# A change to a kernel

A Trainium2 kernel in raw Bass. Each change is traced through the code before it is run; then its result is given, and at the end why.

## The inputs

From the reference program:

~~~python
D_MODEL = 1024
BATCH = 1
SEQ = 512
DEPTH = 1
HEAD_DIM = 64
ROPE_THETA = 10000.0
RMS_EPS = 1e-6
NEG_BIG = -1e30
SWA_HEADS = 8
SWA_KV_HEADS = 2
SWA_WINDOW = 128
SWA_BLOCK = 128
NSA_HEADS = 8
NSA_KV_HEADS = 2
CMP_LEN = 32
CMP_STRIDE = 16
CMP_HIDDEN = 256
SEL_BLOCK = 64
SEL_TOPN = 16
SEL_QCHUNK = 64
NSA_WINDOW = 512
NSA_BLOCK = 128
NSA_N_GATES = 3
KV_W = HEAD_DIM * SWA_KV_HEADS
NKV_W = HEAD_DIM * NSA_KV_HEADS
SPLIT_SIZES = (
    SWA_HEADS * HEAD_DIM, KV_W, KV_W,
    NSA_HEADS * HEAD_DIM,
    NKV_W, NKV_W, NKV_W, NKV_W, NKV_W, NKV_W,
    NSA_HEADS * NSA_N_GATES,
)
IN_WIDTH = sum(SPLIT_SIZES)
MIX_WIDTH = (SWA_HEADS + NSA_HEADS) * HEAD_DIM
PEER_HEADS = 8
N_KEYS = 128
N_EXPERTS = N_KEYS * N_KEYS
PEER_QDIM = 256
PEER_TOPK = 16
PEER_CHUNK = 128
kernel_name = "hymba_swa_sink_nsa_peer_block"
_drawn_inputs = setup_inputs
def setup_inputs(seed: int = 0) -> dict:
    key = jax.random.key(seed)
    ks = jax.random.split(key, 20)
    f32 = jnp.float32
    nrm = lambda k, shape, scale: jax.random.normal(k, shape, f32) * scale
    L = DEPTH
    return {
        "x": nrm(ks[0], (BATCH, SEQ, D_MODEL), 1.0),
        "positions": jnp.broadcast_to(jnp.arange(SEQ, dtype=jnp.int32)[None, :], (BATCH, SEQ)),
        "norm_attn": 1.0 + nrm(ks[1], (L, D_MODEL), 0.02),
        "w_in": nrm(ks[2], (L, D_MODEL, IN_WIDTH), D_MODEL ** -0.5),
        "attn_sinks": nrm(ks[3], (L, SWA_HEADS), 0.5),
        "cmp_k_pos": nrm(ks[4], (L, CMP_LEN, HEAD_DIM), 0.1),
        "cmp_k_w1": nrm(ks[5], (L, CMP_LEN * HEAD_DIM, CMP_HIDDEN), (CMP_LEN * HEAD_DIM) ** -0.5),
        "cmp_k_w2": nrm(ks[6], (L, CMP_HIDDEN, HEAD_DIM), CMP_HIDDEN ** -0.5),
        "cmp_v_pos": nrm(ks[7], (L, CMP_LEN, HEAD_DIM), 0.1),
        "cmp_v_w1": nrm(ks[8], (L, CMP_LEN * HEAD_DIM, CMP_HIDDEN), (CMP_LEN * HEAD_DIM) ** -0.5),
        "cmp_v_w2": nrm(ks[9], (L, CMP_HIDDEN, HEAD_DIM), CMP_HIDDEN ** -0.5),
        "w_out": nrm(ks[10], (L, MIX_WIDTH, D_MODEL), MIX_WIDTH ** -0.5),
        "norm_ffn": 1.0 + nrm(ks[11], (L, D_MODEL), 0.02),
        "peer_w_query": nrm(ks[12], (L, D_MODEL, PEER_HEADS * PEER_QDIM), D_MODEL ** -0.5),
        "peer_sub_keys_1": nrm(ks[13], (L, N_KEYS, PEER_QDIM // 2), (PEER_QDIM // 2) ** -0.5),
        "peer_sub_keys_2": nrm(ks[14], (L, N_KEYS, PEER_QDIM // 2), (PEER_QDIM // 2) ** -0.5),
        "peer_expert_down": nrm(ks[15], (L, N_EXPERTS, D_MODEL), D_MODEL ** -0.5),
        "peer_expert_up": nrm(ks[16], (L, N_EXPERTS, D_MODEL), 0.5),
        "norm_f": 1.0 + nrm(ks[17], (D_MODEL,), 0.02),
    }
def setup_inputs(seed=0):
    import zlib
    import numpy as np
    out = dict(_drawn_inputs(seed))
    spreads = {}
    factors = {'norm_attn': 2.812,
     'attn_sinks': 18.427,
     'cmp_k_pos': 4.063,
     'norm_f': 8.254,
     'cmp_v_pos': 3.284,
     'norm_ffn': 3.609}
    for name, (base, spread) in spreads.items():
        noise = np.random.default_rng([zlib.crc32(name.encode()), seed]).standard_normal(out[name].shape)
        drawn = base * np.exp(spread * noise) if base else spread * noise
        out[name] = __import__('jax').numpy.asarray(drawn.astype(out[name].dtype))
    for name, factor in factors.items():
        out[name] = (out[name] * factor).astype(out[name].dtype)
    return out
~~~

## The kernel

This version passes the check below. Parts that the changes do not touch are left out, as marked.

~~~python
import concourse.bass as bass
from concourse import mybir
from concourse.alu_op_type import AluOpType as ALU
import numpy as np
F32, F32R, BF16 = mybir.dt.float32, mybir.dt.float32r, mybir.dt.bfloat16
U32, I32 = mybir.dt.uint32, mybir.dt.int32
ACT = mybir.ActivationFunctionType
X_AXIS = mybir.AxisListType.X
P = 128
T, D = 512, 1024
KC, TB = D // P, T // P
DH, HALF = 64, 32
HEADS, GROUPS = 8, 2
HPG = HEADS // GROUPS
COLS = 512
N_GATES = 3 * HEADS
CMP_LEN, CMP_STRIDE, CMP_HIDDEN = 32, 16, 256
NC = (T - CMP_LEN) // CMP_STRIDE + 1
LP = CMP_LEN // 2
CP = NC + 1
PH, NK, TOPK = 8, 128, 16
NEG = -1e30
EPS = 1e-6
TILES_IN, TILES_OUT, TILES_Q = 4, 2, 4
TILES = TILES_IN + TILES_OUT + TILES_Q
GC = 8
NG = NK // GC
GB = 4
NGB = NK // GB
TG = 32
NTG = T // TG
PSTEP = 4
DR = 4
E_REST = 2 * PH
E_SLOTS = E_REST + 6
E_GATES = E_REST + 10
E_LAST = E_GATES + NTG
NE = E_LAST + 6
POOL_KEYS = {4: 0, 6: 1, 9: 2, 11: 3, 13: 4, 15: 5, 18: 6, 20: 7}
NSUB = NE // GB
G0 = NE // GC
TWO_PI = 2.0 * np.pi
PI_A = 6.28125
PI_B = float(np.float32(np.round((TWO_PI - PI_A) * 2.0 ** 19) / 2.0 ** 19))
PI_C = float(np.float32(TWO_PI - PI_A - PI_B))
ROUND = 1.5 * 2.0 ** 23
PI_CLAMP = float(np.nextafter(np.float32(np.pi), np.float32(0)))
SWA, SEL, WIN = range(3)
UNITS = [(qb, br, h) for qb in range(TB) for br in (SWA, SEL, WIN) for h in range(HEADS)]
K_OF = {SWA: 0, SEL: 2, WIN: 3}
STEP_QB = 3 * HEADS
def width(qb, br):
    return min(qb + 1, 2) * P if br == SWA else (qb + 1) * P
def tile_used(i):
    if i < TILES_IN:
        return "pj_done", TB * (i + 1)
    if i < TILES_IN + TILES_OUT:
        return "wo_ps", TB * (i - TILES_IN + 1)
    return "q_ps", 4 * (i - TILES_IN - TILES_OUT + 1)
def banks_before(g):
    return (g - G0) * 8 + NSUB * 8
def f32(ap):
    return ap.bitcast(F32)
def build(nc, x, pos, params, consts, consts_b, wts, wgate, w1, w2, subkeys, normf, down, up, y):
    at = [16512]
    def size(shape, dt):
        return int(np.prod(shape[1:])) * (2 if dt == BF16 else 4)
    def place(name, shape, dt, offset):
        return nc.alloc_sbuf_tensor_at(name, shape, dt, offset=offset)
    def sb(name, shape, dt=F32):
        t = place(name, shape, dt, at[0])
        at[0] += (size(shape, dt) + 31) // 32 * 32
        return t
# ... lines 74 to 93 left out
    nt = sb("nt", [P, TB])
    base = at[0]
    w_raw = [sb(f"w_raw{i}", [P, KC, COLS]) for i in range(2)]
    w_lo = [place(f"w_lo{i}", [P, KC, COLS], F32R, base + i * 16384) for i in range(2)]
    w_hi = [sb(f"w_hi{i}", [P, KC, COLS], F32R) for i in range(2)]
    q_g1 = place("q_g1", [P, 2, HPG, T], F32, base + 16384)
    after_w = at[0]
    xs = sb("xs", [P, TB, D])
    mixed = xs
# ... lines 103 to 107 left out
    gexp = sb("gexp", [P, TB, N_GATES])
    stage = at[0]
    cos2 = sb("cos2", [P, TB, 2, HALF])
    sin2 = sb("sin2", [P, TB, 2, HALF])
# ... lines 112 to 114 left out
    red2 = sb("red2", [P, TB, HALF])
    scratch = at[0]
    rp_c = [sb(f"rp_c{i}", [P, COLS]) for i in range(2)]
    rp_s = [sb(f"rp_s{i}", [P, COLS]) for i in range(2)]
    roped = [sb(f"roped{i}", [P, COLS]) for i in range(2)]
    wg_at = at[0]
    wg_raw = sb("wg_raw", [P, KC, N_GATES])
    wg_lo = place("wg_lo", [P, KC, N_GATES], F32R, wg_at)
# ... lines 123 to 126 left out
    gexp_T = place("gexp_T", [N_GATES, T], F32, scratch + 10 * 1024)
    end_proj = at[0]
    at[0] = stage
    pr = [sb(f"pr{i}", [P, COLS]) for i in range(3)]
    pt = [sb(f"pt{i}", [P, COLS]) for i in range(3)]
    o_tmp = sb("o_tmp", [P, COLS])
    c_sc = sb("c_sc", [P, TB, HEADS, CP])
    c_pT = sb("c_pT", [P, GROUPS, P])
    assert at[0] <= end_proj
    at[0] = end_proj
    hid_T = [sb(f"hid_T{i}", [GROUPS * NC, CMP_HIDDEN]) for i in range(2)]
    hid = sb("hid", [P, GROUPS * 2, CP])
# ... lines 139 to 148 left out
    c_sum = sb("c_sum", [P, TB, HEADS])
    c_coef = sb("c_coef", [P, TB, HEADS])
    assert at[0] <= 229368, at[0]
    at[0] = after_w
    cand = sb("cand", [P, TB, TOPK, TOPK])
    candw = sb("candw", [P, TB, TOPK * TOPK])
    hit_0 = [sb(f"hit0{s}", [P, TB, TOPK, TOPK]) for s in range(2)]
    assert at[0] == after_w + 16384
    q_sb = [sb(f"q_sb{i}", [P, T]) for i in range(2)]
    sk = sb("sk", [P, 2, NK])
    work = [sb(f"work{i}", [P, TB, NK]) for i in range(2)]
    tv = [[sb(f"tv{r}{s}", [P, TB, TOPK]) for s in range(2)] for r in range(2)]
    ti = [[sb(f"ti{r}{s}", [P, TB, TOPK], U32) for s in range(2)] for r in range(2)]
    tif = [[sb(f"tif{r}{s}", [P, TB, TOPK]) for s in range(2)] for r in range(2)]
    posn = sb("posn", [P, TB, TOPK], U32)
    pab = [[sb(f"pab{r}{s}", [P, TB, TOPK], U32) for s in range(2)] for r in range(2)]
    hit = [hit_0, [sb(f"hit1{s}", [P, TB, TOPK, TOPK]) for s in range(2)]]
    sl_r = [sb(f"sl_r{i}", [P, T]) for i in range(2)]
    score = sb("score", [P, TB, PH, TOPK])
    key = [sb(f"key{s}", [P, TB, PH, TOPK]) for s in range(2)]
    g_sum = sb("g_sum", [P, TB, PH])
    at[0] = slots = max(at[0], base + 11 * NK * TG * 2 + 2 * NGB * TG * GB * 4)
    sl_key = [sb(f"sl_key{s}", [P, T], BF16) for s in range(2)]
    sl_g = [sb(f"sl_g{i}", [P, T], BF16) for i in range(3)]
    assert at[0] <= 229368, at[0]
    tail = (229368 - 7 * 4096) // 32 * 32
    assert at[0] <= tail, (at[0], tail)
    at[0] = tail
    f_raw = [sb(f"f_raw{i}", [P, KC, P]) for i in range(2)]
    f_lo = [sb(f"f_lo{i}", [P, KC, P], F32R) for i in range(2)]
    f_hi = [sb(f"f_hi{i}", [P, KC, P], F32R) for i in range(2)]
    f_act = [sb(f"f_act{i}", [P, T]) for i in range(2)]
    at[0] = base
    iota_k = sb("iota_k", [P, NK, TG], BF16)
    oh = [[sb(f"oh{r}{i}", [P, NK, TG], BF16) for i in range(2)] for r in range(2)]
    gp = [[sb(f"gp{r}{i}", [P, NK, TG], BF16) for i in range(3)] for r in range(2)]
    ev = [sb(f"ev{i}", [P, NGB, TG, GB]) for i in range(2)]
    assert at[0] <= slots, (at[0], slots)
    at[0] = base
    d_raw = sb("d_raw", [P, DR, KC, P])
    d_lo = place("d_lo", [P, DR, KC, P], F32R, base)
    d_hi = sb("d_hi", [P, 2, KC, P], F32R)
    u_raw = sb("u_raw", [P, DR, D])
    u_hi = sb("u_hi", [P, GC, D], F32R)
    u_lo = sb("u_lo", [P, GC, D], F32R)
    w_e_hi = sb("w_e_hi", [P, GC, T], F32R)
    w_e_lo = sb("w_e_lo", [P, GC, T], F32R)
    a_early = place("a_early", [P, GC, T], F32, base)
    g_early = place("g_early", [P, T, GB], F32, base + DR * D * 4)
    g_sb = sb("g_sb", [P, 2, T, GB])
    a_sb = sb("a_sb", [P, 2, T])
    assert at[0] <= 229368, at[0]
    nf = place("nf", [P, D], F32, base)
    junk = place("junk", [P, D], F32, after_w + 16384)
    gates_dram = nc.dram_tensor("gates_dram", (P, NTG, NGB, TG * GB), F32, kind="Internal").ap()
    act_dram = nc.dram_tensor("act_dram", (NE, P, T), F32, kind="Internal").ap()
    bank = [nc.alloc_psum_tensor(f"bank{i}", [P, 512], F32) for i in range(8)]
    sems = {}
    def S(name):
        if name not in sems:
            sems[name] = nc.alloc_semaphore(name)
        return sems[name]
    x_v = x.rearrange("(b p) d -> b p d", p=P)
    y_v = y.rearrange("(b p) d -> b p d", p=P)
    with nc.Block() as block:
        @block.sync
        def _(sp):
# ... lines 216 to 220 left out
            sp.dma_start(posi[:], pos).then_inc(S("const_loaded"), 16)
            sp.dma_start(cstb[:], consts_b[:, 0:384]).then_inc(S("const_loaded"), 16)
            sp.dma_start(wg_raw[:], wgate.rearrange("p (k c) -> p k c", k=KC)).then_inc(S("wg_loaded"), 16)
            def early_down(f, r):
                if not (isinstance(f, int) and f < 2):
                    sp.wait_ge(S("f_lo_done"), f - 1)
                sp.dma_start(f_raw[r][:], down[bass.ts(f, 1)].rearrange("o p (k e) -> p (o k) e", k=KC))\
                    .then_inc(S(f"f_loaded{r}"), 16)
            for i in range(TILES_IN + TILES_OUT + 2):
# ... lines 230 to 234 left out
                w_i = wts[i].rearrange("p (k c) -> p k c", k=KC)
                if i == 0:
                    sp.dma_start(w_raw[0][:, 0:KC // 2], w_i[:, 0:KC // 2]).then_inc(S("w0_loaded"), 16)
                    sp.dma_start(w_raw[0][:, KC // 2:], w_i[:, KC // 2:]).then_inc(S("w_loaded0"), 16)
                else:
                    sp.dma_start(w_raw[i % 2][:], w_i).then_inc(S(f"w_loaded{i % 2}"), 16)
                if i == TILES_IN + TILES_OUT:
                    sp.wait_ge(S("mixed_done"), 1)
                    sp.dma_start(sk[:], subkeys.rearrange("p (s k) -> p s k", s=2)).then_inc(S("sk_loaded"), 16)
            for f in range(E_GATES + 1):
                if f == 0:
                    sp.wait_ge(S("mixed_done"), 1)
                early_down(f, f % 2)
                if f in (4, 8):
                    i = TILES - 2 + (f == 8)
                    used, count = tile_used(i - 2)
                    sp.wait_ge(S(used), count)
                    sp.dma_start(w_raw[i % 2][:], wts[i].rearrange("p (k c) -> p k c", k=KC))\
                      .then_inc(S(f"w_loaded{i % 2}"), 16)
                if f == E_REST + 1:
                    sp.wait_ge(S("q_ps"), 2 * PH)
                    sp.dma_start(iota_k[:], consts_b[:, 384:384 + NK * TG].rearrange("p (k t) -> p k t", t=TG))\
                      .then_inc(S("iota_loaded"), 16)
            with sp.Fori(0, NTG // 2) as o:
                for r in range(2):
                    i = o * 2 + r
                    early_down(i + E_GATES + 1, 1 - r)
            def early_up(n, c):
                if n >= 1:
                    sp.wait_ge(S("u_lo_done"), (n - 1) * GB + c + 1)
                sp.dma_start(u_raw[:, c], up[n * GB + c]).then_inc(S(f"us_loaded{c}"), 16)
            def early_acts(n):
                h = slice(n % 2 * GB, n % 2 * GB + GB)
                if n >= 2:
                    sp.wait_ge(S("w_done"), (n - 1) * GB)
                sp.dma_start(a_early[:, h], act_dram[n * GB:(n + 1) * GB].rearrange("e p t -> p e t"))\
                  .then_inc(S(f"as_loaded{n % 2}"), 16)
                if n == 0:
                    for r in range(2):
                        sp.wait_ge(S(f"ev_stored{r}"), 16 * (NTG // 2))
                else:
                    sp.wait_ge(S("w_done"), n * GB)
                sp.dma_start(g_early[:].rearrange("p (i t) k -> p i (t k)", i=NTG), gates_dram[:, :, n])\
                  .then_inc(S("gs_loaded"), 16)
            sp.wait_ge(S("gate_mm"), NTG * (TG // PSTEP))
            for n in range(2):
                for c in range(GB):
# ... lines 282 to 297 left out
            def loads(g, c):
                e = g * GC + c
                if not (isinstance(g, int) and e < NE + DR):
                    sp.wait_ge(S("pd_done"), e - NE - DR + 1)
                sp.dma_start(d_raw[:, c % DR], down[bass.ts(e, 1)].rearrange("o p (k e) -> p (o k) e", k=KC))\
                  .then_inc(S(f"d_loaded{c % DR}"), 16)
                sp.wait_ge(S("u_lo_done"), e - DR + 1)
                sp.dma_start(u_raw[:, c % DR], up[bass.ts(e, 1)].rearrange("o p d -> p (o d)"))\
                  .then_inc(S(f"u_loaded{c % DR}"), 16)
                if c % GB == 0:
                    b = c // GB
                    sp.wait_ge(S("w_done"), e - GB)
                    sp.dma_start(g_sb[:, b].rearrange("p (i t) k -> p i (t k)", i=NTG),
                                 gates_dram[:, :, bass.ts(g * 2 + b, 1)].rearrange("p i o x -> p i (o x)"))\
                      .then_inc(S(f"g_loaded{b}"), 16)
            for c in range(GC):
                loads(G0, c)
            with sp.Fori(G0 + 1, NG) as g:
                for c in range(GC):
                    loads(g, c)
            sp.wait_ge(S("pd_done"), NK - NE)
            sp.dma_start(nf[:], normf.partition_broadcast(P).rearrange("p o d -> p (o d)")).then_inc(S("nf_loaded"), 16)
            for b in range(TB):
# ... lines 321 to 324 left out
        def _(pool):
# ... lines 326 to 336 left out
            def early_low(f, r):
                pool.wait_ge(S("f_hi_done"), f + 1)
                nc.gpsimd.tensor_tensor(f_lo[r][:], f_raw[r][:], f32(f_hi[r][:]), ALU.subtract)\
                    .then_inc(S("f_lo_done"), 1)
            def chosen_keys(hd):
                r = hd % 2
                for s in range(2):
                    pool.wait_ge(S("hit_eq"), 2 * hd + s + 1)
                    nc.gpsimd.tensor_tensor(
                        hit[r][s][:], hit[r][s][:],
                        tif[r][s][:].unsqueeze(2).broadcast_to([P, TB, TOPK, TOPK]), ALU.mult)\
                        .then_inc(S("hit_done"), 1)
            def w_low(i, part):
                k = slice(part * 3, min(part * 3 + 3, KC))
                if i < 8:
                    pool.wait_ge(S("w_hi_done"), i + 1)
                else:
                    pool.wait_ge(S("w_part_hi"), (i - 8) * 3 + part + 1)
                ins = nc.gpsimd.tensor_tensor(w_lo[i % 2][:, k], w_raw[i % 2][:, k], f32(w_hi[i % 2][:, k]),
                                              ALU.subtract)
                ins.then_inc(S("w_part_lo"), 1)
            for part in range(3):
                w_low(6, part)
# ... lines 360 to 371 left out
        def _(act):
            def split_w(i):
                act.wait_ge(S(f"w_loaded{i % 2}"), 16 * (i // 2 + 1))
                if i >= 2:
                    used, count = tile_used(i - 2)
                    act.wait_ge(S(used), count)
                nc.scalar.activation(w_hi[i % 2][:], w_raw[i % 2][:], ACT.Copy).then_inc(S("w_hi_done"), 1)
            def split_w_part(i, part):
                k = slice(part * 3, min(part * 3 + 3, KC))
                if part == 0:
                    act.wait_ge(S(f"w_loaded{i % 2}"), 16 * (i // 2 + 1))
                    used, count = tile_used(i - 2)
                    act.wait_ge(S(used), count)
                nc.scalar.activation(w_hi[i % 2][:, k], w_raw[i % 2][:, k], ACT.Copy).then_inc(S("w_part_hi"), 1)
# ... lines 386 to 402 left out
            def evac_hi(rep, gain):
                for k in range(KC):
                    if rep == 0 and k == KC // 2:
                        act.wait_ge(S("w_loaded0"), 16)
                        nc.scalar.activation(w_hi[0][:, k:], w_raw[0][:, k:], ACT.Copy).then_inc(S("w_hi_done"), 1)
                    act.wait_ge(S("hT_ps"), rep * KC + k + 1)
                    nc.scalar.activation(h_hi[:, k], bank[k][:], ACT.Copy,
                                         **({} if gain is None else {"scale": gain[:, k:k + 1]}))\
                      .then_inc(S("h_hi_done"), 1)
# ... lines 412 to 420 left out
            for i, (dst, src) in enumerate(((sin2, red), (cos2, red2))):
                for half in range(2):
                    nc.scalar.activation(dst[:, :, half], src[:], ACT.Sin,
                                         scale=-1.0 if i == 0 and half == 0 else 1.0).then_inc(S("tables"), 1)
            def evac_T(u):
                n, b = divmod(u, TB)
                act.wait_ge(S("tT_done"), u + 1)
                src = bank[4 + u % 2][:].rearrange("p (j t) -> p j t", j=4)
                if n < 2:
                    nc.scalar.activation(qT[:, n, :, b * P:(b + 1) * P], src, ACT.Copy, scale=DH ** -0.5)\
                      .then_inc(S("evT"), 1)
                else:
                    nc.scalar.activation(kT[:, :, b * P:(b + 1) * P], src, ACT.Copy).then_inc(S("evT"), 1)
# ... lines 434 to 491 left out
            def early_high(f, r):
                act.wait_ge(S(f"f_loaded{r}"), (f - r) * 8 + 16)
                if not (isinstance(f, int) and f < 2):
                    act.wait_ge(S("f_ps"), f - 1)
                nc.scalar.activation(f_hi[r][:], f_raw[r][:], ACT.Copy).then_inc(S("f_hi_done"), 1)
            def early_gelu(f, r):
                act.wait_ge(S("f_ps"), f + 1)
                if not (isinstance(f, int) and f < 2):
                    act.wait_ge(S(f"f_stored{r}"), (f - r) * 8)
                nc.scalar.activation(f_act[r][:], bank[6 + r][:], ACT.Gelu).then_inc(S("f_gelu"), 1)
                act.wait_ge(S("f_gelu"), f + 1)
                act.dma_start(act_dram[bass.ts(f, 1)].rearrange("o p t -> p (o t)"), f_act[r][:])\
                   .then_inc(S(f"f_stored{r}"), 16)
# ... lines 505 to 524 left out
            def evac_gates(i, r, q):
                n = i * (TG // PSTEP) + q
                act.wait_ge(S("gate_mm"), n + 1)
                if q == 0:
                    wait_slot(i, r)
                src = bank[2 + q % 4][:].rearrange("p (t b k) -> p t b k", t=PSTEP, k=GB)
                dst = ev[r][:, :, q * PSTEP:(q + 1) * PSTEP].rearrange("p b t k -> p t b k")
                nc.scalar.activation(dst, src, ACT.Copy).then_inc(S("ev_full"), 1)
            def wait_slot(i, r):
                if not (isinstance(i, int) and i < 2):
                    act.wait_ge(S(f"ev_stored{r}"), (i - r) * 8)
            def gate_step(i, r):
                f = i + E_GATES
                early_high(f, r)
                early_gelu(f - 1, 1 - r)
                for q in range(TG // PSTEP):
                    evac_gates(i, r, q)
                act.wait_ge(S("ev_full"), (i + 1) * (TG // PSTEP))
                act.dma_start(gates_dram[:, bass.ts(i, 1)].rearrange("p o b x -> p (o b) x"),
                              ev[r][:].rearrange("p b t k -> p b (t k)"))\
                   .then_inc(S(f"ev_stored{r}"), 16)
# ... lines 546 to 550 left out
            def early_u_high(n, c):
                act.wait_ge(S(f"us_loaded{c}"), 16 * (n + 1))
                if n >= 2:
                    act.wait_ge(S("pu_done"), 8 * (n - 1))
                nc.scalar.activation(u_hi[:, n % 2 * GB + c], u_raw[:, c], ACT.Copy).then_inc(S("u_hi_done"), 1)
# ... lines 556 to 566 left out
            def d_high(g, c):
                e = g * GC + c
                act.wait_ge(S(f"d_loaded{c % DR}"), ((g - G0) * 2 + c // DR + 1) * 16)
                if not (isinstance(g, int) and e < NE + 2):
                    act.wait_ge(S("pd_done"), e - NE - 1)
                nc.scalar.activation(d_hi[:, c % 2], d_raw[:, c % DR], ACT.Copy).then_inc(S("d_hi_done"), 1)
# ... lines 573 to 594 left out
        def _(dve):
            done = [0]
            def link(ins):
                done[0] += 1
                ins.then_inc(S("dve_link"), 1)
                dve.wait_ge(S("dve_link"), done[0])
            V = nc.vector
            def split_w(i):
                dve.wait_ge(S("w_hi_done"), i + 1)
                V.tensor_tensor(w_lo[i % 2][:], w_raw[i % 2][:], f32(w_hi[i % 2][:]), ALU.subtract)\
                 .then_inc(S("w_lo_done"), 1)
            def rstd_of(n, b):
                i = n * TB + b
                c = slice(b, b + 1)
                dve.wait_ge(S("ssq_done"), i + 1)
                V.tensor_scalar(ms[:, c], ssq[:, c], 1.0 / D, EPS, ALU.mult, ALU.add).then_inc(S("ms_done"), 1)
                dve.wait_ge(S("root_done"), i + 1)
                link(V.reciprocal(rstd[:, c], rt[:, c]))
                link(V.tensor_tensor(nt[:, c], rstd[:, c], rstd[:, c], ALU.mult))
                link(V.tensor_tensor(nt[:, c], nt[:, c], ms[:, c], ALU.mult))
                link(V.tensor_scalar(nt[:, c], nt[:, c], -0.5, 1.5, ALU.mult, ALU.add))
                link(V.tensor_tensor(rstd[:, c], rstd[:, c], nt[:, c], ALU.mult))
            def scale_rows(n, b):
                rstd_of(n, b)
                V.tensor_scalar(xs[:, b], xt[:, b], rstd[:, b:b + 1], None, ALU.mult).then_inc(S("xs_done"), 1)
            def final_rows(b):
                rstd_of(2, b)
                if b == 0:
                    dve.wait_ge(S("nf_loaded"), 16)
                V.scalar_tensor_tensor(xt[:, b], xt[:, b], rstd[:, b:b + 1], nf[:], ALU.mult, ALU.mult)\
                 .then_inc(S("y_done"), 1)
            def evac_lo(rep, gain):
                for k in range(KC):
# ... lines 628 to 635 left out
                    else:
                        V.scalar_tensor_tensor(h_lo[:, k], bank[k][:], gain[:, k:k + 1], f32(h_hi[:, k]),
                                               ALU.mult, ALU.subtract).then_inc(S("h_lo_done"), 1)
            for b in range(TB):
                scale_rows(0, b)
# ... lines 641 to 659 left out
            for t in (red, red2):
                V.tensor_scalar(t[:], t[:], PI_CLAMP, -PI_CLAMP, ALU.min, ALU.max).then_inc(S("angles"), 1)
            dve.wait_ge(S("tables"), 4)
            heads = lambda ap: ap.rearrange("p (h f d) -> p h f d", h=HEADS, f=2)
            for u in range(12):
# ... lines 665 to 672 left out
                for half in range(2):
                    ins = V.tensor_tensor(heads(rp_s[u % 2][:])[:, :, half], ps[:, :, 1 - half],
                                          sin2[:, b, half].unsqueeze(1).broadcast_to([P, HEADS, HALF]), ALU.mult)
                ins.then_inc(S("pj_free"), 1)
                dve.wait_ge(S("pj_free"), u + 1)
                if u >= 2:
# ... lines 679 to 721 left out
            def finish(gi):
# ... lines 723 to 739 left out
                if br == SWA:
                    V.tensor_tensor(out_a, o, co, ALU.mult).then_inc(S("o_free"), 1)
                else:
                    V.tensor_tensor(o_tmp[:].rearrange("p (h d) -> p h d", h=HEADS), o, co, ALU.mult)\
# ... lines 744 to 747 left out
            for s in range(len(UNITS) + 12):
                qb, in_qb = divmod(s, STEP_QB)
                if s < len(UNITS):
# ... lines 751 to 776 left out
                    if s in (7, 8):
                        dve.wait_ge(S("c_exp"), 1)
                        for q in range(2 * s - 14, 2 * s - 12):
                            c_q = c_sc[:, q, :, 0:NC]
                            V.tensor_tensor(c_q, c_q, cmp_vis[:, q, 0:NC].unsqueeze(1).broadcast_to([P, HEADS, NC]),
                                            ALU.mult).then_inc(S("c_p"), 1)
                    if s == 9:
                        dve.wait_ge(S("c_p"), TB)
# ... lines 785 to 819 left out
            LOW = -3.0e38
            def keys_of(hd):
                r = hd % 2
                for s in range(2):
                    dve.wait_ge(S("hit_done"), 2 * hd + s + 1)
                    V.tensor_reduce(key[s][:, :, hd], hit[r][s][:], X_AXIS, ALU.add).then_inc(S("key_done"), 1)
            def top16(vals, idx, src, tmp):
                for b in range(TB):
                    V.max(vals[b][:, 0:8], src[b]).then_inc(S("top_a"), 1)
                top_count[0] += TB
                for b in range(TB):
# ... lines 831 to 833 left out
                for b in range(TB):
                    dve.wait_ge(S("top_b"), top_count[0] - TB + b + 1)
                    V.max(vals[b][:, 8:16], tmp[b]).then_inc(S("top_c"), 1)
                for b in range(TB):
                    dve.wait_ge(S("top_c"), top_count[0] - TB + b + 1)
# ... lines 839 to 841 left out
            for hd in range(PH):
                r = hd % 2
                for s in range(2):
# ... lines 845 to 851 left out
                    top16([tv[r][s][:, b] for b in range(TB)], [ti[r][s][:, b] for b in range(TB)],
                          [src[:, b * NK:(b + 1) * NK] for b in range(TB)],
                          [work[s][:, b] for b in range(TB)]).then_inc(S("s_free"), 1)
                dve.wait_ge(S("s_free"), 2 * hd + 2)
                for b in range(TB):
                    V.tensor_tensor(cand[:, b], tv[r][0][:, b].unsqueeze(2).broadcast_to([P, TOPK, TOPK]),
                                    tv[r][1][:, b].unsqueeze(1).broadcast_to([P, TOPK, TOPK]), ALU.add)\
                     .then_inc(S("cand_done"), 1)
                dve.wait_ge(S("cand_done"), TB * (hd + 1))
# ... lines 861 to 864 left out
                V.tensor_copy(tif[r][1][:], ti[r][1][:])
                V.tensor_scalar(pab[r][0][:], posn[:], 4, None, ALU.logical_shift_right)
                link(V.tensor_scalar(pab[r][1][:], posn[:], TOPK - 1, None, ALU.bitwise_and))
                if hd >= 2:
                    dve.wait_ge(S("key_done"), 2 * (hd - 1))
                for s in range(2):
                    V.tensor_tensor(hit[r][s][:].rearrange("p b k r -> p (b k) r"),
                                    pab[r][s][:].rearrange("p b k -> p (b k)").unsqueeze(2)
                                    .broadcast_to([P, TB * TOPK, TOPK]),
                                    iota16.unsqueeze(1).broadcast_to([P, TB * TOPK, TOPK]), ALU.is_equal)\
                     .then_inc(S("hit_eq"), 1)
                if hd >= 1:
                    keys_of(hd - 1)
            link(V.tensor_copy(g_sum[:], score[:, :, :, 0]))
            sv = score[:].rearrange("p b h k -> p (b h) k")
            gv = g_sum[:].rearrange("p b h -> p (b h)").unsqueeze(2).broadcast_to([P, TB * PH, TOPK])
            V.tensor_tensor(sv, sv, gv, ALU.subtract).then_inc(S("score_shift"), 1)
            keys_of(PH - 1)
            dve.wait_ge(S("score_exp"), 1)
            link(V.tensor_reduce(g_sum[:].rearrange("p b h -> p (b h)"), sv, X_AXIS, ALU.add))
            link(V.reciprocal(g_sum[:], g_sum[:]))
            V.tensor_tensor(sv, sv, gv, ALU.mult).then_inc(S("gate_done"), 1)
            dve.wait_ge(S("slot_ps"), 3)
            V.tensor_copy(sl_key[0][:], bank[1][:]).then_inc(S("slot_done"), 1)
            V.tensor_copy(sl_key[1][:], bank[2][:]).then_inc(S("slot_done"), 1)
            link(V.tensor_copy(sl_g[0][:], bank[0][:]))
            link(V.tensor_tensor(sl_r[0][:], bank[0][:], sl_g[0][:], ALU.subtract))
            link(V.tensor_copy(sl_g[1][:], sl_r[0][:]))
            link(V.tensor_tensor(sl_r[1][:], sl_r[0][:], sl_g[1][:], ALU.subtract))
            link(V.tensor_copy(sl_g[2][:], sl_r[1][:]))
            dve.wait_ge(S("iota_loaded"), 16)
            def one_hots(i, r):
                if not (isinstance(i, int) and i < 2):
                    dve.wait_ge(S("gate_mm"), (i - 1) * (TG // PSTEP))
                tok = bass.ts(i, TG)
                cols = lambda t: t[:, tok].unsqueeze(1).broadcast_to([P, NK, TG])
                V.tensor_tensor(oh[r][0][:], iota_k[:], cols(sl_key[0]), ALU.is_equal).then_inc(S("oh_a"), 1)
                V.tensor_tensor(oh[r][1][:], iota_k[:], cols(sl_key[1]), ALU.is_equal)
                dve.wait_ge(S("oh_a"), i + 1)
                for j in range(3):
                    ins = V.tensor_tensor(gp[r][j][:], oh[r][0][:], cols(sl_g[j]), ALU.mult)
                ins.then_inc(S("oh_done"), 1)
            for i in range(2):
                one_hots(i, i)
            with dve.Fori(1, NTG // 2) as o:
                for r in range(2):
                    one_hots(o * 2 + r, r)
            def accumulate(before, n):
                dve.wait_ge(S("pu_done"), before + n + 1)
                o = xt[:, n // 2, (n % 2) * COLS:(n % 2 + 1) * COLS]
                V.tensor_tensor(o, o, bank[4 + n % 4][:], ALU.add).then_inc(S("acc_done"), 1)
            def early_u_low(n, c):
                e, j = n * GB + c, n % 2 * GB + c
                dve.wait_ge(S("u_hi_done"), e + 1)
                V.tensor_tensor(u_lo[:, j], u_raw[:, c], f32(u_hi[:, j]), ALU.subtract).then_inc(S("u_lo_done"), 1)
            def early_weights(n, c):
                e, j = n * GB + c, n % 2 * GB + c
                dve.wait_ge(S("gs_loaded"), 16 * (n + 1))
                dve.wait_ge(S(f"as_loaded{n % 2}"), 16 * (n // 2 + 1))
                V.tensor_tensor(a_early[:, j], a_early[:, j], g_early[:, :, c], ALU.mult).then_inc(S("w_step"), 1)
                dve.wait_ge(S("w_step"), 2 * e + 1)
                V.tensor_copy(w_e_hi[:, j], a_early[:, j]).then_inc(S("w_step"), 1)
                dve.wait_ge(S("w_step"), 2 * e + 2)
                V.tensor_tensor(w_e_lo[:, j], a_early[:, j], f32(w_e_hi[:, j]), ALU.subtract).then_inc(S("w_done"), 1)
            def d_low(g, c):
                e = (g - G0) * GC + c
                dve.wait_ge(S("d_hi_done"), e + 1)
                V.tensor_tensor(d_lo[:, c % DR], d_raw[:, c % DR], f32(d_hi[:, c % 2]), ALU.subtract)\
                 .then_inc(S("d_lo_done"), 1)
            def group(g, last):
                for c in range(GC):
# ... lines 936 to 940 left out
                    if c % GB == 0:
                        dve.wait_ge(S(f"g_loaded{b}"), 16 * (g - G0) + 16)
                    V.tensor_tensor(a_sb[:, c % 2], a_sb[:, c % 2], g_sb[:, b, :, c % GB], ALU.mult)\
                     .then_inc(S("w_step"), 1)
                    dve.wait_ge(S("w_step"), 2 * e + 1)
# ... lines 946 to 949 left out
                    if c < GC - 2:
                        d_low(g, c + 2)
                    elif not last:
                        d_low(g + 1, c + 2 - GC)
                for n in range(8):
                    accumulate(banks_before(g), n)
                    if last and n % 2 == 1:
                        final_rows(n // 2)
            for c in range(GB):
# ... lines 959 to 974 left out
            group(G0, False)
            with dve.Fori(G0 + 1, NG - 1) as g:
                group(g, False)
            group(NG - 1, True)
        @block.tensor
        def _(pe):
            def transposes(rep, src):
                for b in range(TB):
                    if rep != 1:
                        pe.wait_ge(S("xs_done"), (rep // 2) * TB + b + 1)
                    for k in range(KC):
                        t = nc.tensor.transpose(bank[k][:, b * P:(b + 1) * P], src[:, b, k * P:(k + 1) * P], ident)
                        if b == TB - 1:
                            t.then_inc(S("hT_ps"), 1)
            def mm3(out, a_hi, a_lo, b_hi, b_lo, n, last):
                for j, (a, b) in enumerate(((a_hi, b_hi), (a_hi, b_lo), (a_lo, b_hi))):
                    m = nc.tensor.matmul(out, a, b, start=(n == 0 and j == 0), stop=(n == last and j == 2))
                return m
            pe.wait_ge(S("cst_loaded"), 16)
            transposes(0, xs)
            def rope_T(u):
                pe.wait_ge(S("rope_done"), u + 1)
                if u >= 2:
                    pe.wait_ge(S("evT"), u - 1)
                for j in range(4):
                    t = nc.tensor.transpose(bank[4 + u % 2][:, j * P:(j + 1) * P],
                                            roped[u % 2][:, j * P:(j + 1) * P], ident)
                t.then_inc(S("tT_done"), 1)
# ... lines 1003 to 1078 left out
            for s in range(len(UNITS) + 12):
# ... lines 1080 to 1119 left out
                if s < len(UNITS) and in_qb == 10:
# ... lines 1121 to 1123 left out
                    for g in range(GROUPS):
                        t = nc.tensor.transpose(bank[7][:, 256 + g * P:256 + (g + 1) * P],
                                                c_sc[:, qb, g * HPG:(g + 1) * HPG].rearrange("p h c -> p (h c)"), ident)
                    t.then_inc(S("c_T"), 1)
                if s < len(UNITS) and in_qb == 13:
                    pe.wait_ge(S("c_pT_done"), qb + 1)
                    for g in range(GROUPS):
                        m = nc.tensor.matmul(bank[7][:, g * 256:(g + 1) * 256], c_pT[:, g],
                                             vbd[:, g].rearrange("p j d -> p (j d)"), start=True, stop=True)
                    m.then_inc(S("c_o"), 1)
            pe.wait_ge(S("mixed_done"), 1)
            transposes(1, mixed)
            for n in range(2 * TB):
# ... lines 1137 to 1140 left out
                if n >= 4:
                    pe.wait_ge(S("x1_done"), n - 3)
                tok = slice(b * P, (b + 1) * P)
                for k in range(KC):
                    if n == 0:
                        pe.wait_ge(S("h_lo_done"), KC + k + 1)
                    m = mm3(bank[n % 4][:], h_hi[:, k, tok], h_lo[:, k, tok],
                            w_hi[i % 2][:, k], w_lo[i % 2][:, k], k, KC - 1)
                m.then_inc(S("wo_ps"), 1)
# ... lines 1150 to 1152 left out
            def early_score(f, r):
                pe.wait_ge(S("f_lo_done"), f + 1)
                if not (isinstance(f, int) and f < 2):
                    pe.wait_ge(S("f_gelu"), f - 1)
                for k in range(KC):
                    m = mm3(bank[6 + r][:], f_hi[r][:, k], f_lo[r][:, k], h_hi[:, k], h_lo[:, k], k, KC - 1)
                m.then_inc(S("f_ps"), 1)
            def key_scores(v):
                if v >= 4:
                    pe.wait_ge(S("s_free"), v - 3)
                pe.wait_ge(S("q_done"), v + 1)
                for b in range(TB):
                    m = nc.tensor.matmul(bank[2 + v % 4][:, b * NK:(b + 1) * NK],
                                         q_sb[v % 2][:, b * P:(b + 1) * P], sk[:, v % 2], start=True, stop=True)
                m.then_inc(S("s_ps"), 1)
            for v in range(2 * PH):
# ... lines 1169 to 1173 left out
                for k in range(KC):
                    if v == 0:
                        pe.wait_ge(S("h_lo_done"), 2 * KC + k + 1)
                    c = slice((v % 4) * P, (v % 4 + 1) * P)
                    m = mm3(bank[v % 2][:], w_hi[i % 2][:, k, c], w_lo[i % 2][:, k, c],
                            h_hi[:, k], h_lo[:, k], k, KC - 1)
                m.then_inc(S("q_ps"), 1)
                if v >= 1:
                    key_scores(v - 1)
                early_score(v, v % 2)
            key_scores(2 * PH - 1)
            for f in range(E_REST, E_GATES):
                early_score(f, f % 2)
                if f == E_SLOTS:
                    pe.wait_ge(S("gate_done"), 1)
                    pe.wait_ge(S("key_done"), 2 * PH)
                    for n, src in enumerate((score, key[0], key[1])):
                        for b in range(TB):
                            t = nc.tensor.transpose(bank[n][:, b * P:(b + 1) * P],
                                                    src[:, b].rearrange("p h k -> p (h k)"), ident)
                        t.then_inc(S("slot_ps"), 1)
            def gate_rows(i, r):
                pe.wait_ge(S("oh_done"), i + 1)
                for q in range(TG // PSTEP):
                    n = i * (TG // PSTEP) + q
                    if not (isinstance(n, int) and n < 4):
                        pe.wait_ge(S("ev_full"), n - 3)
                    for tt in range(PSTEP):
                        t = q * PSTEP + tt
                        for j in range(3):
                            m = nc.tensor.matmul(bank[2 + q % 4][:, tt * NK:(tt + 1) * NK], oh[r][1][:, :, t],
                                                 gp[r][j][:, :, t], start=(j == 0), stop=(j == 2))
                    m.then_inc(S("gate_mm"), 1)
            for i in range(2):
                gate_rows(i, i)
                early_score(i + E_GATES, i)
            with pe.Fori(1, NTG // 2) as o:
                for r in range(2):
                    gate_rows(o * 2 + r, r)
                    early_score(o * 2 + r + E_GATES, r)
            for f in range(E_LAST, NE):
                early_score(f, f % 2)
            pe.wait_ge(S("ev_full"), NTG * (TG // PSTEP))
            def early_group(n, half):
                for j in range(8):
                    b, side = divmod(j, 2)
                    if not (isinstance(n, int) and n == 0 and j < 4):
                        pe.wait_ge(S("acc_done"), n * 8 + j - 3)
                    elif j == 2:
                        pe.wait_ge(S("f_gelu"), NE)
                    tok, cols = slice(b * P, (b + 1) * P), slice(side * COLS, (side + 1) * COLS)
                    for c in range(GB):
                        if j == 0:
                            pe.wait_ge(S("w_done"), n * GB + c + 1)
                        e = half * GB + c
                        m = mm3(bank[4 + j % 4][:], w_e_hi[:, e, tok], w_e_lo[:, e, tok],
                                u_hi[:, e, cols], u_lo[:, e, cols], c, GB - 1)
                    m.then_inc(S("pu_done"), 1)
            for n in range(2):
                early_group(n, n)
            with pe.Fori(1, NSUB // 2) as o:
                for r in range(2):
                    early_group(o * 2 + r, r)
            def group(g):
                first = isinstance(g, int) and g == G0
                for c in range(GC):
                    e = (g - G0) * GC + c
                    pe.wait_ge(S("d_lo_done"), e + 1)
                    if not (first and c < 2):
                        pe.wait_ge(S("gelu_done"), e - 1)
                    for k in range(KC):
# ... lines 1245 to 1247 left out
                for n in range(8):
                    b, half = divmod(n, 2)
                    pe.wait_ge(S("acc_done"), banks_before(g) + n - 3)
                    tok, cols = slice(b * P, (b + 1) * P), slice(half * COLS, (half + 1) * COLS)
                    for c in range(GC):
                        if n == 0:
                            pe.wait_ge(S("u_lo_done"), g * GC + c + 1)
                            pe.wait_ge(S("w_done"), g * GC + c + 1)
                        m = mm3(bank[4 + n % 4][:], w_e_hi[:, c, tok], w_e_lo[:, c, tok],
                                u_hi[:, c, cols], u_lo[:, c, cols], c, GC - 1)
                    m.then_inc(S("pu_done"), 1)
            group(G0)
            with pe.Fori(G0 + 1, NG) as g:
                group(g)
def constants():
    c = np.zeros((P, 432), np.float32)
    c[:, 0:P] = np.eye(P)
    t = np.arange(T).reshape(TB, P).T
    vis = np.zeros((P, TB, CP), np.float32)
    vis[:, :, :NC] = (np.arange(NC) * CMP_STRIDE + CMP_LEN - 1)[None, None] <= t[:, :, None]
    c[:, 128:256] = np.where(vis > 0, 0.0, NEG).reshape(P, -1)
    c[:, 256:384] = vis.reshape(P, -1)
    c[:, 384:416] = np.float32(10000.0) ** (-np.arange(HALF, dtype=np.float32) / np.float32(HALF))
    c[:, 416:432] = np.arange(TOPK)
    b = np.zeros((P, 384 + NK * TG), np.dtype("bfloat16"))
    b[:, 0:P] = np.eye(P)
    q, k = np.arange(P)[:, None], np.arange(P)[None]
    b[:, P:2 * P] = np.where(k > q, 0.0, NEG)
    b[:, 2 * P:3 * P] = np.where(k <= q, 0.0, NEG)
    b[:, 384:] = np.repeat(np.arange(NK), TG)[None]
    return c, b
def kernel(x, positions, norm_attn, w_in, attn_sinks, cmp_k_pos, cmp_k_w1, cmp_k_w2, cmp_v_pos, cmp_v_w1,
           cmp_v_w2, w_out, norm_ffn, peer_w_query, peer_sub_keys_1, peer_sub_keys_2, peer_expert_down,
           peer_expert_up, norm_f):
    import concourse.bacc as bacc
    from concourse.bass_utils import run_bass_kernel_spmd
    a = lambda v: np.asarray(v)[0]
    kw = HEADS // HPG * DH
    w = a(w_in)
    sizes = [HEADS * DH, kw, kw, HEADS * DH] + [kw] * 6 + [N_GATES]
    qa, ka, va, qb, kc, vc, ks, vs, kw_, vw, gl = np.split(w, np.cumsum(sizes)[:-1], axis=1)
    pairs = lambda q: q.reshape(D, GROUPS, HPG, DH).transpose(0, 2, 1, 3).reshape(D, HEADS * DH)
    tiles = [pairs(qa), pairs(qb), np.concatenate([ka, kc, ks, kw_], 1), np.concatenate([va, vc, vs, vw], 1)]
    for m in (a(w_out), a(peer_w_query)):
        tiles += [m[:, c:c + COLS] for c in range(0, m.shape[1], COLS)]
    chunked = lambda m: m.reshape(KC, P, -1).transpose(1, 0, 2).reshape(P, -1)
    params = np.zeros((P, 96), np.float32)
    params[:, 0:8] = a(norm_attn).reshape(KC, P).T
    params[:, 8:16] = a(norm_ffn).reshape(KC, P).T
    params[:, 16:24] = a(attn_sinks)[None]
    for n, e in enumerate((a(cmp_k_pos), a(cmp_v_pos))):
        params[:, 32 + 32 * n:64 + 32 * n] = np.concatenate([e.T, e.T], 0)
    w1 = lambda m: a(m).reshape(LP, P, CMP_HIDDEN).transpose(1, 0, 2).reshape(P, -1)
    w2 = lambda m: a(m).reshape(2, P, DH).transpose(1, 0, 2).reshape(P, -1)
    c, b = constants()
    arrays = {
        "x_in": a(x), "pos": np.asarray(positions)[0].reshape(TB, P).T, "params": params, "consts": c, "consts_b": b,
        "wts": np.stack([chunked(t) for t in tiles]), "wgate": chunked(gl),
        "w1": np.stack([w1(cmp_k_w1), w1(cmp_v_w1)]), "w2": np.concatenate([w2(cmp_k_w2), w2(cmp_v_w2)], 1),
        "subkeys": np.concatenate([a(peer_sub_keys_1).T, a(peer_sub_keys_2).T], 1),
        "normf": np.asarray(norm_f).reshape(1, D),
        "down": a(peer_expert_down).reshape(NK, P, KC, P).transpose(0, 3, 2, 1).reshape(NK, P, KC * P),
        "up": a(peer_expert_up).reshape(NK, P, D),
    }
    arrays = {k: np.ascontiguousarray(v) for k, v in arrays.items()}
    nc = bacc.Bacc("TRN2", target_bir_lowering=False, num_devices=1)
    ins = [nc.dram_tensor(k, v.shape, mybir.dt.from_np(v.dtype), kind="ExternalInput").ap() for k, v in arrays.items()]
    y = nc.dram_tensor("y", (T, D), F32, kind="ExternalOutput").ap()
    build(nc, *ins, y)
    r = run_bass_kernel_spmd(nc, [arrays], core_ids=[0])
    return r.results[0]["y"].reshape(1, T, D)
~~~

## The check

Each version is built for the chip and then run in the instruction-level simulator with its race detector on. The run must end, and the outputs must be finite and agree with the reference within bounds. A version can fail by a data race, a semaphore race, a deadlock, NaN or inf, wrong values, a read of memory that it has not written, or a refusal by the build. The simulator fills memory that was never written with NaN and refuses most reads of bytes that still belong to an earlier tile. The race detector takes semaphore waits and drains, with what follows from them, as order. Queue order serves between TensorE's matmuls and transposes, except in the row-tile case below; on another engine it does not order a compute instruction's write after an earlier compute instruction's read, whatever the distance. It also counts as data races, when nothing orders them, two engines on one PSUM bank and 32-partition quadrant, reads included; two matmuls from different row tiles of one tiling mode into one bank and quadrant; and two Pool instructions in which different Q7 cores both read or both write the same 16 partitions, the cores being counted from each operand's start partition. A wait on an engine's compute instruction covers its earlier compute instructions. Most reads of SBUF or PSUM bytes last written under another tensor's name are refused, padding included.

## Change 1, to the kernel above

~~~diff
--- before.py
+++ after.py
@@ -167,21 +167,25 @@
     score = sb("score", [P, TB, PH, TOPK])
     key = [sb(f"key{s}", [P, TB, PH, TOPK]) for s in range(2)]
     g_sum = sb("g_sum", [P, TB, PH])
-    at[0] = slots = max(at[0], base + 11 * NK * TG * 2 + 2 * NGB * TG * GB * 4)
-    sl_key = [sb(f"sl_key{s}", [P, T], BF16) for s in range(2)]
-    sl_g = [sb(f"sl_g{i}", [P, T], BF16) for i in range(3)]
-    assert at[0] <= 229368, at[0]
+    ev_at = base + 11 * NK * TG * 2
+    slots = max(at[0], ev_at + 2 * NGB * TG * GB * 4)
+    at[0] = base + 72 * 1024
+    sl_key = [sb(f"sl_key{s}", [P, T]) for s in range(2)]
+    sl_g = [sb(f"sl_g{i}", [P, T]) for i in range(3)]
+    sl_b = [sb(f"sl_b{i}", [P, T], BF16) for i in range(3)]
+    assert at[0] <= ev_at, (at[0], ev_at)
     tail = (229368 - 7 * 4096) // 32 * 32
-    assert at[0] <= tail, (at[0], tail)
+    assert slots <= tail, (slots, tail)
     at[0] = tail
     f_raw = [sb(f"f_raw{i}", [P, KC, P]) for i in range(2)]
     f_lo = [sb(f"f_lo{i}", [P, KC, P], F32R) for i in range(2)]
     f_hi = [sb(f"f_hi{i}", [P, KC, P], F32R) for i in range(2)]
     f_act = [sb(f"f_act{i}", [P, T]) for i in range(2)]
     at[0] = base
-    iota_k = sb("iota_k", [P, NK, TG], BF16)
-    oh = [[sb(f"oh{r}{i}", [P, NK, TG], BF16) for i in range(2)] for r in range(2)]
-    gp = [[sb(f"gp{r}{i}", [P, NK, TG], BF16) for i in range(3)] for r in range(2)]
+    iota_k = sb("iota_k", [P, NK], BF16)
+    oh = [sb(f"oh{r}", [P, TG, NK], BF16) for r in range(2)]
+    gp = [[sb(f"gp{r}{i}", [P, TG, NK], BF16) for i in range(3)] for r in range(2)]
+    at[0] = ev_at
     ev = [sb(f"ev{i}", [P, NGB, TG, GB]) for i in range(2)]
     assert at[0] <= slots, (at[0], slots)
     at[0] = base
@@ -253,7 +257,7 @@
                       .then_inc(S(f"w_loaded{i % 2}"), 16)
                 if f == E_REST + 1:
                     sp.wait_ge(S("q_ps"), 2 * PH)
-                    sp.dma_start(iota_k[:], consts_b[:, 384:384 + NK * TG].rearrange("p (k t) -> p k t", t=TG))\
+                    sp.dma_start(iota_k[:], consts_b[:, 384:384 + NK])\
                       .then_inc(S("iota_loaded"), 16)
             with sp.Fori(0, NTG // 2) as o:
                 for r in range(2):
@@ -887,28 +891,29 @@
             dve.wait_ge(S("slot_ps"), 3)
             V.tensor_copy(sl_key[0][:], bank[1][:]).then_inc(S("slot_done"), 1)
             V.tensor_copy(sl_key[1][:], bank[2][:]).then_inc(S("slot_done"), 1)
-            link(V.tensor_copy(sl_g[0][:], bank[0][:]))
+            link(V.tensor_copy(sl_b[0][:], bank[0][:]))
+            link(V.tensor_copy(sl_g[0][:], sl_b[0][:]))
             link(V.tensor_tensor(sl_r[0][:], bank[0][:], sl_g[0][:], ALU.subtract))
-            link(V.tensor_copy(sl_g[1][:], sl_r[0][:]))
+            link(V.tensor_copy(sl_b[1][:], sl_r[0][:]))
+            link(V.tensor_copy(sl_g[1][:], sl_b[1][:]))
             link(V.tensor_tensor(sl_r[1][:], sl_r[0][:], sl_g[1][:], ALU.subtract))
-            link(V.tensor_copy(sl_g[2][:], sl_r[1][:]))
+            link(V.tensor_copy(sl_b[2][:], sl_r[1][:]))
+            link(V.tensor_copy(sl_g[2][:], sl_b[2][:]))
             dve.wait_ge(S("iota_loaded"), 16)
-            def one_hots(i, r):
-                if not (isinstance(i, int) and i < 2):
+            def one_hots(i):
+                r = i % 2
+                if i >= 2:
                     dve.wait_ge(S("gate_mm"), (i - 1) * (TG // PSTEP))
-                tok = bass.ts(i, TG)
-                cols = lambda t: t[:, tok].unsqueeze(1).broadcast_to([P, NK, TG])
-                V.tensor_tensor(oh[r][0][:], iota_k[:], cols(sl_key[0]), ALU.is_equal).then_inc(S("oh_a"), 1)
-                V.tensor_tensor(oh[r][1][:], iota_k[:], cols(sl_key[1]), ALU.is_equal)
-                dve.wait_ge(S("oh_a"), i + 1)
-                for j in range(3):
-                    ins = V.tensor_tensor(gp[r][j][:], oh[r][0][:], cols(sl_g[j]), ALU.mult)
-                ins.then_inc(S("oh_done"), 1)
-            for i in range(2):
-                one_hots(i, i)
-            with dve.Fori(1, NTG // 2) as o:
-                for r in range(2):
-                    one_hots(o * 2 + r, r)
+                for t in range(TG):
+                    c = slice(i * TG + t, i * TG + t + 1)
+                    V.tensor_scalar(oh[r][:, t], iota_k[:], sl_key[1][:, c], None, ALU.is_equal)
+                    for j in range(3):
+                        ins = V.tensor_scalar(gp[r][j][:, t], iota_k[:], sl_key[0][:, c], sl_g[j][:, c],
+                                              ALU.is_equal, ALU.mult)
+                    if t % PSTEP == PSTEP - 1:
+                        ins.then_inc(S("oh_done"), 1)
+            for i in range(NTG):
+                one_hots(i)
             def accumulate(before, n):
                 dve.wait_ge(S("pu_done"), before + n + 1)
                 o = xt[:, n // 2, (n % 2) * COLS:(n % 2 + 1) * COLS]
@@ -1193,16 +1198,16 @@
                                                     src[:, b].rearrange("p h k -> p (h k)"), ident)
                         t.then_inc(S("slot_ps"), 1)
             def gate_rows(i, r):
-                pe.wait_ge(S("oh_done"), i + 1)
                 for q in range(TG // PSTEP):
                     n = i * (TG // PSTEP) + q
+                    pe.wait_ge(S("oh_done"), n + 1)
                     if not (isinstance(n, int) and n < 4):
                         pe.wait_ge(S("ev_full"), n - 3)
                     for tt in range(PSTEP):
                         t = q * PSTEP + tt
                         for j in range(3):
-                            m = nc.tensor.matmul(bank[2 + q % 4][:, tt * NK:(tt + 1) * NK], oh[r][1][:, :, t],
-                                                 gp[r][j][:, :, t], start=(j == 0), stop=(j == 2))
+                            m = nc.tensor.matmul(bank[2 + q % 4][:, tt * NK:(tt + 1) * NK], oh[r][:, t],
+                                                 gp[r][j][:, t], start=(j == 0), stop=(j == 2))
                     m.then_inc(S("gate_mm"), 1)
             for i in range(2):
                 gate_rows(i, i)
@@ -1269,12 +1274,12 @@
     c[:, 256:384] = vis.reshape(P, -1)
     c[:, 384:416] = np.float32(10000.0) ** (-np.arange(HALF, dtype=np.float32) / np.float32(HALF))
     c[:, 416:432] = np.arange(TOPK)
-    b = np.zeros((P, 384 + NK * TG), np.dtype("bfloat16"))
+    b = np.zeros((P, 384 + NK), np.dtype("bfloat16"))
     b[:, 0:P] = np.eye(P)
     q, k = np.arange(P)[:, None], np.arange(P)[None]
     b[:, P:2 * P] = np.where(k > q, 0.0, NEG)
     b[:, 2 * P:3 * P] = np.where(k <= q, 0.0, NEG)
-    b[:, 384:] = np.repeat(np.arange(NK), TG)[None]
+    b[:, 384:] = np.arange(NK)[None]
     return c, b
 def kernel(x, positions, norm_attn, w_in, attn_sinks, cmp_k_pos, cmp_k_w1, cmp_k_w2, cmp_v_pos, cmp_v_w1,
            cmp_v_w2, w_out, norm_ffn, peer_w_query, peer_sub_keys_1, peer_sub_keys_2, peer_expert_down,
~~~

### Trace

1. Hunks in order.
 - Layout: `sl_key`, `sl_g` become F32, `sl_b` (BF16) is new; all move from `slots` to `base + 72 * 1024`. `ev` is pinned at `ev_at`. `iota_k` shrinks to [P, NK]; `oh` becomes one tile per r, `gp` three per r, laid out [P, TG, NK].
 - SP: the iota DMA reads `consts_b[:, 384:384 + NK]`.
 - DVE: the split of bank[0] goes through `sl_b`; `one_hots` is unrolled over 16 chunks of 32 tokens, with `tensor_scalar` and [P, 1] scalars. `oh_a` goes; `oh_done` now rises 8 times per chunk.
 - PE: `gate_rows` waits `oh_done` at n + 1 for each q and takes contiguous operands.
 - Host: `consts_b` narrows to 512 columns.

2. Space, as offsets from base. `w_raw` and `w_hi` take 65536, so `after_w` = 65536. From there: cand 65536, candw 69632, hit_0[0] 73728, hit_0[1] 77824, q_sb 81920..86016, sk ..87040, work ..91136, tv, ti, tif ..94208, posn ..94464, pab ..95488, hit1 ..103680, sl_r ..107776, score ..109824, key ..113920, g_sum ..114048. `ev_at` = 11*128*32*2 = 90112; two ev of 16384 end at 122880, so `slots` = base + 122880. The new sl tiles: 73728 + 4096 = 77824, + 6144 = 83968, + 3072 = 87040, at most 90112. The assert holds by 3072 bytes. The tail assert now lacks the old 5120 bytes of sl tiles, so it is looser than before.

3. Does the matrix part reach the sl tiles? iota_k 0..256, oh 256..16640, gp 16640..65792. This stops 7936 bytes short of 73728. It reaches the first 256 bytes of cand. ev starts at 90112, above 87040. No live pair among iota, oh, gp, sl and ev overlaps.

4. What lay under the sl tiles? sl_key covers hit_0[0], sl_g[0..1] hit_0[1], sl_g[2] q_sb[0], sl_b[0..1] q_sb[1], sl_b[2] sk. Could a DVE read of hit_0 in `keys_of(6)` race the DVE write of `sl_key[0]`, since queue order does not serve here? DVE waits `slot_ps` 3; PE issued those transposes after `pe.wait_ge(S("key_done"), 2 * PH)`, i.e. 16, and `keys_of(6)` gives increments 13 and 14. The semaphore chain orders it. Pool's multiply on hit_0 precedes through `hit_done`. PE's reads of q_sb and sk, in `key_scores(15)`, come before the slot transposes in PE order, and matmuls complete in order, so `slot_ps` covers them too. The q_sb writers precede through `q_done`. The cand reads by DVE lie before those same key reductions.

5. What lay under oh and gp? w_raw, w_lo and w_hi of the last two tiles. The `q_ps` matmuls are PE instructions earlier than the slot transposes, so `slot_ps` 3 covers them; ACT's and Pool's splits of these tiles feed those matmuls. The iota DMA still waits `q_ps` 16 before overwriting base..256.

6. The split chain. `sl_b[0]` ← bank[0], linked; `sl_g[0]` ← sl_b[0], linked; `sl_r[0]` = bank[0] − sl_g[0], linked; likewise for 1 and 2. Every read follows its wait. The two sl_key copies carry only `slot_done`; is their read ordered? The last `link` wait is on a later DVE instruction and covers earlier ones. Values: sl_g holds bf16-rounded numbers in F32, so the bf16 output of gp is exact, and the three terms are the same as before.

7. Operand legality. `tensor_scalar(gp, iota_k[:], sl_key[0][:, c], sl_g[j][:, c], is_equal, mult)` has two pointer scalars. The Trainium skill, on DVE scalar operands, says two pointer scalars in one instruction must share a dtype: both are F32, which the new declarations supply. The input is bf16 holding 0..127, exact; the compare runs in fp32. Input and output are both [P, 128]. All operands start at partition 0. The oh form with scalar2 None matches the existing use with `rstd`. The result (iota == key0) * g is what the removed pair of instructions made.

8. PE side. Before: stationary `oh[r][1]` (from key 1), moving gp (from key 0). Now `oh[r][:, t]` compares sl_key[1], and gp uses sl_key[0]. Same orientation; output is [key1, key0], 128 columns at tt*128 of a bank of 512. Both operands are bf16, [P, 128].

9. Counts. Chunk 0: increments at t = 3, 7, ..., 31 give 1..8; q = 0 waits for 1, q = 7 for 8. Token t = 3's last instruction is gp[2], and the wait covers oh and gp of tokens 0..3. Chunk 7 (register form on PE): n = 56 + q waits 57..64; DVE has 56 after chunk 6. Chunk 15, q = 7: n = 127 waits for 128 = 16*8. While PE reads tokens 0..3, DVE writes 4 and later: disjoint 256-byte rows.

10. Reuse of oh[r], gp[r]. Chunk i ≥ 2 waits `gate_mm` (i − 1)*8: i = 2 waits 8, exactly chunk 0's matmuls; i = 15 waits 112, chunk 13's. These cover reads of all four tiles, and earlier DVE writes through `oh_done`. Could this lock? DVE needs only chunk i − 2 of PE, PE needs chunk i of DVE, ACT's order is unchanged; the finer PE wait only lets PE start sooner.

11. Does an earlier PE start expose anything? The first gate matmul into bank 2 needs `oh_done` 1, after DVE's bank[2] and bank[0] reads. ACT writes ev[0], over hit1 and most of sl_r, after `gate_mm` 1, which comes after the linked last read of sl_r. score and key were transposed by PE before that.

12. After the gates: u_hi is 40960..73728, u_lo 73728..106496, so u_lo[0..3] now covers the sl tiles. `early_u_low` on DVE waits `u_hi_done`, ACT waits `us_loaded`, and SP issued that DMA after `gate_mm` 128. That needed `oh_done` 128, the last reader of sl. Ordered. a_early and g_early (0..24576) and u_raw (24576..40960) over iota, oh and gp follow the same `gate_mm` wait. w_e_lo no longer lies over sl at all.

13. Host and leftovers. `b[:, 384:]` has 128 columns and `np.arange(NK)[None]` fills them; the DMA reads 384..511, in bounds; cstb reads 0..383. No printed line waits on `oh_a` or otherwise on `oh_done`. Partly left-out ranges (ACT 505 to 524, 546 to 550; DVE 959 to 974) cannot be checked for such a wait; nothing printed suggests one.

14. Weighing. The riskiest new access is the DVE write of `sl_key[0]` and `sl_g` over hit_0 and q_sb, closed by `dve.wait_ge(S("slot_ps"), 3)` behind PE's `key_done` 16. Next is the later u_lo write over sl, closed by SP's `gate_mm` wait of 128. No fault was found; a pass is forecast.

Verdict before the run: it passes the check (chance of passing: 90 in 100).

### Result

The version passed the check. It also gave the right result on a Trainium2 chip.

## Why change 1 passed

A near version failed with a data race:

~~~text
RaceCondition: Single-core race (core 0)
WRITE(u_lo_187) without proper synchronization with prior op READ(ev0_180) that updates ev_stored0 to 128, but this WRITE only waited on ev_stored0 >= 112. The prior op is SDMA packets on HWDGE queue of Activation (qActDynamicHW) engines 0,1,2,3,4,5,6,7,8,9,10,11,12,13,14,15 (#54 on engine 0).
[cut]
~~~

From that version to this one:

~~~diff
--- before.py
+++ after.py
@@ -168,11 +168,13 @@
     key = [sb(f"key{s}", [P, TB, PH, TOPK]) for s in range(2)]
     g_sum = sb("g_sum", [P, TB, PH])
-    at[0] = slots = max(at[0], base + (8 * TG + 1) * NK * 2 + 2 * NGB * TG * GB * 4)
+    ev_at = base + 11 * NK * TG * 2
+    slots = max(at[0], ev_at + 2 * NGB * TG * GB * 4)
+    at[0] = base + 72 * 1024
     sl_key = [sb(f"sl_key{s}", [P, T]) for s in range(2)]
     sl_g = [sb(f"sl_g{i}", [P, T]) for i in range(3)]
     sl_b = [sb(f"sl_b{i}", [P, T], BF16) for i in range(3)]
-    assert at[0] <= 229368, at[0]
+    assert at[0] <= ev_at, (at[0], ev_at)
     tail = (229368 - 7 * 4096) // 32 * 32
-    assert at[0] <= tail, (at[0], tail)
+    assert slots <= tail, (slots, tail)
     at[0] = tail
     f_raw = [sb(f"f_raw{i}", [P, KC, P]) for i in range(2)]
@@ -184,4 +186,5 @@
     oh = [sb(f"oh{r}", [P, TG, NK], BF16) for r in range(2)]
     gp = [[sb(f"gp{r}{i}", [P, TG, NK], BF16) for i in range(3)] for r in range(2)]
+    at[0] = ev_at
     ev = [sb(f"ev{i}", [P, NGB, TG, GB]) for i in range(2)]
     assert at[0] <= slots, (at[0], slots)
~~~

The easiest place to break is where `ev` lies relative to `u_lo`. Taken from `base`, `u_lo` spans 73728 to 106496, in rows of 4096 bytes. `at[0] = ev_at` keeps `ev[0]` at 90112 to 106496, the address it had before the change. That is exactly rows 4 to 7, which `early_u_low` first writes at n = 1. `ev[1]` lies under `w_e_hi`, whose first write waits for `gs_loaded`. SP issues that DMA only after `sp.wait_ge(S(f"ev_stored{r}"), 16 * (NTG // 2))`, which is 128.

In the near version `ev` followed the compact `gp`. `ev[0]` was then 65792 to 82176, under rows 0, 1 and the first 256 bytes of row 2. Those rows are written at n = 0, and their `early_up` DMAs sit behind `gate_mm` 128, which does not cover the last store out of `ev[0]`. The 112 in the message matches the last `wait_slot` for r = 0, (14 - 0) * 8. The missing 16 is the store of chunk 14.

For rows 4 to 7 the protection is likely that `early_up(1, c)` follows `early_acts(0)`; those call lines are left out. The deciding rule is in the message and the check: a DMA's read must be ordered, by semaphore waits or drains and what follows from them, before a compute instruction overwrites its bytes; here that is the wait on `ev_stored` to its full count.

The trace in hindsight. Step 12 came closest. It mapped `u_lo` at 73728 to 106496 and ordered rows 0 to 3 against the sl tiles through `gate_mm` 128. It never asked about the store DMAs that read `ev[0]` under rows 4 to 7, or `ev[1]` under `w_e_hi`, although step 2 had both addresses. `gate_mm` alone would not close those. Step 13 named left-out ranges; the SP order within the early loop, which likely protects rows 4 to 7, was not named. The result settles the doubt about unseen waits on `oh_a` or `oh_done`, and the chip gave the right result. Whether the near version's race harms a chip was not run.

To carry over. When a change shrinks buffers and so could move a neighbour that DMAs read from, recompute which later tensor rows fall on it, and check that their first writer follows the DMA's full completion count, not merely the compute that came before.
